# Attention value product split by query half over two PSUM banks, with explicitly managed slots for the transposed probabilities

A Trainium2 kernel in Tile, reviewed for correctness before it was run.

## The reference

~~~python
import math
import jax, jax.numpy as jnp
from jax import lax
import numpy as np
D_MODEL = 1024
BATCH = 1
SEQ = 4096
DEPTH = 1
D_MIX = D_MODEL
D_ATTN = D_MIX // 2
D_POOL = D_MIX - D_ATTN
HEAD_DIM = 64
N_Q_HEADS = D_ATTN // HEAD_DIM
N_KV_HEADS = 2
Q_PER_KV = N_Q_HEADS // N_KV_HEADS
D_KV = N_KV_HEADS * HEAD_DIM
WINDOW = 128
BLOCK = 128
N_BUCKETS = 32
MAX_DISTANCE = 128
POOL_WINDOWS = (2, 4, 8, 16)
N_POOL_GROUPS = len(POOL_WINDOWS)
POOL_GROUP = D_POOL // N_POOL_GROUPS
D_IN = 2 * D_ATTN + 2 * D_KV + 2 * D_POOL
EPS = 1e-6
NEG = -1e30
kernel_name = "hymba_bidir_swa_pool_hybrid"
def rmsnorm(x, g):
    xf = x.astype(jnp.float32)
    y = xf * lax.rsqrt(jnp.mean(xf * xf, axis=-1, keepdims=True) + EPS)
    return (y * g.astype(jnp.float32)).astype(x.dtype)
def t5_bucket(rel):
    nb = N_BUCKETS // 2
    max_exact = nb // 2
    ret = jnp.where(rel > 0, nb, 0)
    n = jnp.abs(rel)
    nf = jnp.maximum(n, 1).astype(jnp.float32)
    large = max_exact + (jnp.log(nf / max_exact) / math.log(MAX_DISTANCE / max_exact)
                         * (nb - max_exact)).astype(jnp.int32)
    large = jnp.minimum(large, nb - 1)
    return ret + jnp.where(n < max_exact, n, large)
def banded_attention(q, k, v, rel_bias, sink):
    B, S = q.shape[0], q.shape[1]
    nb = S // BLOCK
    qb = q.reshape(B, nb, BLOCK, N_KV_HEADS, Q_PER_KV, HEAD_DIM)
    pad = ((0, 0), (BLOCK, BLOCK), (0, 0), (0, 0))
    kp = jnp.pad(k, pad).reshape(B, nb + 2, BLOCK, N_KV_HEADS, HEAD_DIM)
    vp = jnp.pad(v, pad).reshape(B, nb + 2, BLOCK, N_KV_HEADS, HEAD_DIM)
    kw = jnp.concatenate([kp[:, :-2], kp[:, 1:-1], kp[:, 2:]], axis=2)
    vw = jnp.concatenate([vp[:, :-2], vp[:, 1:-1], vp[:, 2:]], axis=2)
    scale = HEAD_DIM ** -0.5
    s = jnp.einsum('bnqkgd,bnskd->bnkgqs', qb, kw).astype(jnp.float32) * scale
    qi = jnp.arange(BLOCK)[:, None]
    kj = jnp.arange(3 * BLOCK)[None, :]
    rel = (kj - BLOCK) - qi
    bias = rel_bias.astype(jnp.float32)[t5_bucket(rel)]
    bias = jnp.transpose(bias, (2, 0, 1)).reshape(N_KV_HEADS, Q_PER_KV, BLOCK, 3 * BLOCK)
    key_pos = jnp.arange(nb)[:, None] * BLOCK - BLOCK + jnp.arange(3 * BLOCK)[None, :]
    valid = (jnp.abs(rel) <= WINDOW)[None] & ((key_pos >= 0) & (key_pos < S))[:, None, :]
    s = jnp.where(valid[None, :, None, None], s + bias[None, None], NEG)
    sk = sink.astype(jnp.float32).reshape(1, 1, N_KV_HEADS, Q_PER_KV, 1, 1)
    m = jnp.maximum(jnp.max(s, axis=-1, keepdims=True), sk)
    p = jnp.exp(s - m)
    p = p / (jnp.sum(p, axis=-1, keepdims=True) + jnp.exp(sk - m))
    o = jnp.einsum('bnkgqs,bnskd->bnqkgd', p.astype(v.dtype), vw)
    return o.reshape(B, S, N_Q_HEADS * HEAD_DIM)
def multiscale_pool(u, pool_w, pool_scale):
    B, S, _ = u.shape
    uf = u.astype(jnp.float32)
    c = jnp.concatenate([jnp.zeros((B, 1, D_POOL), jnp.float32), jnp.cumsum(uf, axis=1)], axis=1)
    t = jnp.arange(S)
    outs = []
    for gi, w in enumerate(POOL_WINDOWS):
        left = w // 2
        right = w - 1 - left
        lo = jnp.maximum(t - left, 0)
        hi = jnp.minimum(t + right + 1, S)
        sl = slice(gi * POOL_GROUP, (gi + 1) * POOL_GROUP)
        cg = c[..., sl]
        mean = (cg[:, hi] - cg[:, lo]) / (hi - lo).astype(jnp.float32)[None, :, None]
        outs.append(mean - uf[..., sl])
    y = jnp.stack(outs, axis=2)
    y = jnp.einsum('bsgc,gcd->bsgd', y, pool_w.astype(jnp.float32)).reshape(B, S, D_POOL)
    return (y * pool_scale.astype(jnp.float32)).astype(u.dtype)
def setup_inputs(seed: int = 0) -> dict:
    key = jax.random.key(seed)
    ks = jax.random.split(key, 10)
    f32 = jnp.float32
    x = jax.random.normal(ks[0], (BATCH, SEQ, D_MODEL), f32)
    pre_norm_g = 1.0 + 0.05 * jax.random.normal(ks[1], (DEPTH, D_MODEL), f32)
    w_in = jax.random.normal(ks[2], (DEPTH, D_MODEL, D_IN), f32) * D_MODEL ** -0.5
    rel_bias = 0.5 * jax.random.normal(ks[3], (N_BUCKETS, N_Q_HEADS), f32)
    attn_sink = 0.5 * jax.random.normal(ks[4], (DEPTH, N_Q_HEADS), f32)
    pool_w = jax.random.normal(ks[5], (DEPTH, N_POOL_GROUPS, POOL_GROUP, POOL_GROUP), f32) * POOL_GROUP ** -0.5
    pool_scale = 1.0 + 0.1 * jax.random.normal(ks[6], (DEPTH, D_POOL), f32)
    w_out = jax.random.normal(ks[7], (DEPTH, D_MIX, D_MODEL), f32) * D_MIX ** -0.5
    post_norm_g = 1.0 + 0.05 * jax.random.normal(ks[8], (DEPTH, D_MODEL), f32)
    return {"x": x, "pre_norm_g": pre_norm_g, "w_in": w_in, "rel_bias": rel_bias,
            "attn_sink": attn_sink, "pool_w": pool_w, "pool_scale": pool_scale,
            "w_out": w_out, "post_norm_g": post_norm_g}
def reference(x, pre_norm_g, w_in, rel_bias, attn_sink, pool_w, pool_scale, w_out, post_norm_g):
    B, S, _ = x.shape
    splits = [D_ATTN, D_ATTN + D_KV, D_ATTN + 2 * D_KV,
              2 * D_ATTN + 2 * D_KV, 2 * D_ATTN + 2 * D_KV + D_POOL]
    for l in range(DEPTH):
        h = rmsnorm(x, pre_norm_g[l])
        proj = jnp.einsum('bsd,de->bse', h, w_in[l])
        q, k, v, g_a, u_p, g_p = jnp.split(proj, splits, axis=-1)
        q = q.reshape(B, S, N_Q_HEADS, HEAD_DIM)
        k = k.reshape(B, S, N_KV_HEADS, HEAD_DIM)
        v = v.reshape(B, S, N_KV_HEADS, HEAD_DIM)
        a = banded_attention(q, k, v, rel_bias, attn_sink[l]) * jax.nn.silu(g_a)
        p = multiscale_pool(u_p, pool_w[l], pool_scale[l]) * jax.nn.silu(g_p)
        mixed = jnp.einsum('bse,ed->bsd', jnp.concatenate([a, p], axis=-1), w_out[l])
        x = x + rmsnorm(mixed, post_norm_g[l])
    return x
_drawn_inputs = setup_inputs
def setup_inputs(seed=0):
    import zlib
    import numpy as np
    out = dict(_drawn_inputs(seed))
    spreads = {}
    factors = {'attn_sink': 8.0}
    for name, (base, spread) in spreads.items():
        noise = np.random.default_rng([zlib.crc32(name.encode()), seed]).standard_normal(out[name].shape)
        drawn = base * np.exp(spread * noise) if base else spread * noise
        out[name] = __import__('jax').numpy.asarray(drawn.astype(out[name].dtype))
    for name, factor in factors.items():
        out[name] = (out[name] * factor).astype(out[name].dtype)
    return out
~~~

## The kernel before

This version passed the check below.

Parts that the change does not touch are left out, as marked.

~~~python
from contextlib import ExitStack
import numpy as np
import concourse.bass as bass
import concourse.tile as tile
from concourse import mybir
from concourse._compat import with_exitstack
F32 = mybir.dt.float32
F16 = mybir.dt.float16
BF16 = mybir.dt.bfloat16
I32 = mybir.dt.int32
AF = mybir.ActivationFunctionType
ALU = mybir.AluOpType
PSUM = bass.MemoryType.PSUM
DRAM = bass.MemoryType.DRAM
P = 128
S = 4096
D = 1024
KT = D // P
T = 512
NM = S // T
NB = S // P
BPM = T // P
NH = 8
PT_BUFS = 3
PN_BUFS = 2
QR = 32
NK = 2 * P + QR
W_BUFS = 6
EPS = 1e-6
NEG = -1e30
NF = 4 * P
FR = 32
A_GP, A_GA, A_U = 0, 4, 8
B_K, B_V, B_Q = 0, 1, 2
SB = 12
O11, O12, O21, O22, OT1, OT2, OT4, OT3 = range(8)
HK = KT // 2
UT = 2 * P
NU = S // UT
H_SCALE = 2.0**9
HALF = 2 * P
X_SQ = 1.0 / (D**0.5 * H_SCALE)
W_SCALE = 2.0**14
QKV_EVAC = 2.0**-13
UP_EVAC = 2.0**-35
GA_SCALE = 2.0**-35
P_SCALE = 2.0**14
@with_exitstack
def hybrid_layer(ctx: ExitStack, tc, io, out):
    nc = tc.nc
    ctx.enter_context(nc.allow_low_precision("float16 pairs that carry a float32"))
    const = ctx.enter_context(tc.tile_pool(name="const", bufs=1))
    comm = ctx.enter_context(tc.tile_pool(name="comm", bufs=2))
    dram = ctx.enter_context(tc.tile_pool(name="dram", bufs=1, space=DRAM))
    gemm = ctx.enter_context(tc.tile_pool(name="gemm", bufs=1, space=PSUM))
    banks = [0]
    def bank(name):
        banks[0] += 1
        return gemm.tile([P, T], F32, name=name, tag=f"acc{banks[0] % 3}")
    g_pre = const.tile([P, KT], F32, name="g_pre")
    nc.sync.dma_start(g_pre, io["g_pre"])
    mhalf = const.tile([P, 1], F32, name="mhalf")
    nc.vector.memset(mhalf, -0.5)
    raw = const.tile([P, W_BUFS, D], F32, name="raw")
    ybig = const.tile([P, 4, D], F32, name="ybig")
    xt = const.tile([P, 3, 2, 2, HK, HALF], F16, name="xt")
    raw16 = raw.rearrange("p s d -> p (s d)").bitcast(F16)
    wb_h = raw16[:, : 6 * D].rearrange("p (j k c) -> p j k c", j=6, k=KT)
    wb_l = raw16[:, 6 * D :].rearrange("p (j k c) -> p j k c", j=6, k=KT)
# ... lines 70 to 74 left out
    sc = const.tile([P, 18], F32, name="sc")
    isc = const.tile([P, 18], F32, name="isc")
    cg = const.tile([P, 8], F32, name="cg")
    usc = const.tile([P, 4], F32, name="usc")
    cga = const.tile([P, 2], F32, name="cga")
    invc = const.tile([P, NH], F32, name="invc")
    negc = const.tile([P, NH], F32, name="negc")
    nsink = const.tile([P, NH], F32, name="nsink")
    rowsc = const.tile([P, KT], F32, name="rowsc")
    sigma = const.tile([P, 1], F32, name="sigma")
    epss = const.tile([P, 1], F32, name="epss")
    psc = const.tile([P, 4], F32, name="psc")
    f_row = dram.tile([NH, 512], F32, name="f_row")
    f_scr = dram.tile([NH, FR + 1, NF], F32, name="f_scr")
    x_scr = dram.tile([NU, P, 2, 2, HK, HALF], F16, name="x_scr")
    rs_scr = dram.tile([NM, T], F32, name="rs_scr")
    yp_scr = dram.tile([NB, P, 4, P], F32, name="yp_scr")
    ga_scr = dram.tile([NB, P, 4, P], F32, name="ga_scr")
    w_scr = dram.tile([8, P, 2, HK, 512], F16, name="w_scr")
    wb_scr = dram.tile([2, P, 2, D], F16, name="wb_scr")
    wq_scr = dram.tile([8, P, 2, 2, 512], F16, name="wq_scr")
    y_scr = dram.tile([NM, 2, P, 2, 2, HK, HALF], F16, name="y_scr")
    def scale_pow(dst, n2, floor, top, op=ALU.add):
        m2 = comm.tile([P, 1], F32, name="m2", tag="m2")
        nc.vector.tensor_reduce(out=m2, in_=n2, axis=mybir.AxisListType.X, op=op)
        m3 = comm.tile([P, 1], F32, name="m3", tag="m3")
# ... lines 101 to 103 left out
        m4 = comm.tile([P, 1], F32, name="m4", tag="m4")
# ... lines 105 to 108 left out
        nc.vector.tensor_scalar(
            out=m4.bitcast(I32), in0=m4.bitcast(I32), scalar1=23, scalar2=None,
            op0=ALU.logical_shift_left,
        )
# ... lines 113 to 117 left out
    with ExitStack() as actx:
        pa = actx.enter_context(tc.tile_pool(name="pa", bufs=2))
        pa1 = actx.enter_context(tc.tile_pool(name="pa1", bufs=1))
        psa = actx.enter_context(tc.tile_pool(name="psa", bufs=2, space=PSUM))
        ones16 = pa1.tile([P, P], BF16, name="ones16")
        nc.vector.memset(ones16, 1.0)
        ones32 = pa1.tile([P, P], F32, name="ones32")
        nc.vector.memset(ones32, 1.0)
        wa = pa1.tile([P, 3, 2, 7 * HK, HALF], F16, name="wa")
        cbig = pa1.tile([P, 8, T], F32, name="cbig")
        edge = pa1.tile([P, 4, 16], F32, name="edge")
        pw = pa1.tile([P, 4, P], F32, name="pw")
        wsq = pa1.tile([P, 18], F32, name="wsq")
        osq = pa1.tile([P, KT], F32, name="osq")
# ... lines 132 to 134 left out
        E = mybir.EngineType
# ... lines 136 to 140 left out
        def first_use():
            nc.scalar.activation(pa1.tile([P, 1], F32, name="dummya"), mhalf, AF.Silu)
        def x_load(b):
            nc.sync.dma_start(ybig[:, b], io["x"][b * P : (b + 1) * P, :])
        def x_square(b, eng=None, src=None):
            junk = pa.tile([P, D], BF16, name=f"jk{b}", tag="sq")
            m, i = divmod(b, BPM)
            if i == 0:
                rs_t[m] = pa.tile([P, 2, BPM], F32, name=f"ssq{m}", tag="ssq")
# ... lines 150 to 188 left out
        XB, WB, YB = (2, 1, 0), (0, 2, 1), (1, 0, 2)
# ... lines 190 to 195 left out
        PLACE = {
# ... lines 197 to 199 left out
        def x_nat(b):
            xn_t[b] = pa.tile([P, D], F32, name=f"xn{b}", tag="xn")
# ... lines 202 to 206 left out
        def rs_spread(m):
            rb_t[m] = pa1.tile([P, T], F32, name=f"rb{m}", tag="rb")
# ... lines 209 to 249 left out
        gg = pa.tile([P, KT, P], BF16, name="gg", tag="yt")
# ... lines 251 to 262 left out
        def raw_put(key):
# ... lines 264 to 268 left out
            if raw_wait:
                raw_load(*raw_wait.pop(0))
        def raw_load(key, src):
            if raw_free:
# ... lines 273 to 282 left out
        def w_fold(si):
            nc.vector.tensor_tensor(out=raw_k(si), in0=raw_k(si), in1=gb, op=ALU.mult)
        def w_fold_act(si, part):
            for k in range(4 * part, 4 * part + 4):
                nc.scalar.activation(
# ... lines 288 to 291 left out
        def u_prod(j, half):
            wt = raw_of(("u", j))
            pp = psa.tile([P, 4, P], F32, name=f"wup{j}_{half}", tag="wup", bufs=3)
# ... lines 295 to 308 left out
        def w_square_raw(si):
            t = pa.tile([P, 2, T], F32, name=f"sq{si}", tag="gp", bufs=3)
# ... lines 311 to 314 left out
        def w_norm_raw(si, of):
            first = of not in n2_t
            if first:
                n2_t[of] = psa.tile([P, 2, P], F32, name=f"n2_{of}", tag="n2")
# ... lines 319 to 324 left out
        def w_square(si):
            junk = pa.tile([P, D], BF16, name=f"wj{si}", tag="sq")
            nc.scalar.activation(junk, raw_of(si), AF.Square, accum_out=wsq[:, si : si + 1])
        def norm_prod(name, rhs):
            n2_t[name] = psa.tile([P, KT], F32, name=f"n2_{name}", tag="n2")[:, : rhs.shape[1]]
# ... lines 330 to 468 left out
        def row_load():
            row_t["b"] = pa1.tile([32, NH], F32, name="rbias")
            nc.sync.dma_start(row_t["b"], io["rel_bias"])
            row_t["o"] = pa.tile([32, 512], F32, name="onehot", tag="yt")
            nc.sync.dma_start(row_t["o"], io["onehot"])
        def row_prod():
            row_t["p"] = psa.tile([NH, 512], F32, name="fp", tag="wup", bufs=3)
            nc.tensor.matmul(row_t["p"], row_t["b"], row_t["o"], start=True, stop=True)
        def row_keep():
            row_t["s"] = pa.tile([NH, 512], F32, name="fs", tag="yt")
# ... lines 479 to 486 left out
        def small_loads():
            row_t["sk"] = pa1.tile([P, NH], F32, name="sk")
# ... lines 489 to 492 left out
            row_t["m"] = pa1.tile([P, 3 * P], F32, name="mask")
# ... lines 494 to 552 left out
        def out_square(k):
            junk = pa.tile([P, D], BF16, name=f"oj{k}", tag="sq")
# ... lines 555 to 618 left out
        def u_tile(m, n):
            if (m, n) not in u_t:
                u_t[m, n] = pa.tile([P, 2, T + 16], F32, name=f"u{m}_{n}", tag="u", bufs=3)
            return u_t[m, n]
        def g_tile(m, n):
            if (m, n) not in g_t:
                g_t[m, n] = pa.tile([P, 2, T], F32, name=f"gp{m}_{n}", tag="gp", bufs=3)
            return g_t[m, n]
        def ga_tile(*key):
            if key not in s_t:
                s_t[key] = pa.tile(
# ... lines 630 to 660 left out
        def pool_tile(m, j):
# ... lines 662 to 665 left out
            for lv in range(j + 1):
                n -= 1 << lv
                nxt = pa.tile([P, T + 16], F32, name=f"ws{m}_{j}_{lv}", tag="ws")
# ... lines 669 to 683 left out
            if m == NM - 1 and j > 1:
                t = pa.tile([P, D], F32, name=f"yt{m}_{j}", tag="xn")[:, :T]
            else:
                t = pa.tile([P, T], F32, name=f"yt{m}_{j}", tag="yt")
# ... lines 688 to 713 left out
        def warm_up():
            junk = psa.tile([P, 512], F32, name="warm", tag="wup", bufs=3)
            for n in range(6):
                nc.tensor.matmul(junk, ones16, gg[:, :4], start=(n == 0), stop=(n == 5))
        def weight(si, a, k, slot=None):
            g, r = divmod(si, 4)
            n, c = divmod(r, 2)
# ... lines 721 to 762 left out
        QU, QP, QG = 2, 0, 1
        STEPS = (
# ... lines 765 to 768 left out
        def product(m, op, q):
            name, slot, what = STEPS[op]
            if what == "p1":
                acc_t[m, q, "a"] = gemm.tile([P, 2, HALF], F32, name=f"ch{m}_{q}", tag=f"acc{q}")
            elif what == "c11":
                acc_t[m, q, "b"] = psa.tile(
                    [P, 2, HALF], F32, name=f"pb{m}_{q}", tag="wup", bufs=3
                )
            elif what == "c22":
                acc_t[m, q, "a"] = gemm.tile([P, 2, HALF], F32, name=f"cl{m}_{q}", tag=f"acc{q}")
# ... lines 779 to 797 left out
        def dest(m, q, n, h):
# ... lines 799 to 803 left out
            return ga_tile(m, n, h).rearrange("p (c t) -> p c t", c=2)
        def join(m, q, b, part, n, h):
            c = cbig[:, c_t[m, q, part]].rearrange("p (c t) -> p c t", c=2)
            nc.vector.tensor_tensor(
# ... lines 808 to 811 left out
        def silus(m, q, n, h, src):
            for i in range(2):
# ... lines 814 to 816 left out
                )
        def gates(m, q, part, n, h):
            silus(m, q, n, h, cbig[:, c_t[m, q, part]].rearrange("p (c t) -> p c t", c=2))
            c_free.append(c_t.pop((m, q, part)))
# ... lines 821 to 825 left out
        def plain_ga(m, n, h):
            ga_bank[n, h] = acc = (
                psa.tile([P, 2, HALF], F32, name=f"pg{n}{h}", tag="wup", bufs=3) if n
                else gemm.tile([P, 2, HALF], F32, name=f"pg{n}{h}", tag=f"acc{QG}")
# ... lines 830 to 882 left out
        SLOT = 5.2
        PT = 2.62
        OP = 3 * PT
        MACRO = 7 * OP
# ... lines 887 to 1173 left out
    pb = ctx.enter_context(tc.tile_pool(name="pb", bufs=2, reuse_waits="tile"))
    pb1 = ctx.enter_context(tc.tile_pool(name="pb1", bufs=1, reuse_waits="tile"))
    ps_s = ctx.enter_context(tc.tile_pool(name="ps_s", bufs=1, space=PSUM, reuse_waits="tile"))
    ps_o = ctx.enter_context(tc.tile_pool(name="ps_o", bufs=1, space=PSUM, reuse_waits="tile"))
    wo = {
        o: pb1.tile([P, 2, HK, 512], F16, name=f"wo{o}")
# ... lines 1180 to 1182 left out
    RK = 4 * UT
    k_all = pb1.tile([P, 2, RK], F16, name="k_all")
    wq_b = pb1.tile([P, 3, 2, 2, HK, P], F16, name="wq_b")
    p_all = pb1.tile([P, 4, 3 * P], F32, name="p_all")
    q_t, v_t = {}, {}
    def rb(b):
        return NB - 1 - b
    def ru(u):
        return NU - 1 - u
    def x_slot(m, name):
# ... lines 1193 to 1232 left out
    s_bank = [ps_s.tile([P, 2, 512], F32, name=f"s{i}") for i in range(2)]
    def scores(b, half):
        u, tl = b // 2, rb(b) % 2 * P
        kbs = keys(b)
        first = (rb(b) - 1 + kbs[0]) * P
        if 0 < b < NB - 2:
            parts = [(QR * r, QR, QR * r, QR * r + NK) for r in range(P // QR)]
        else:
            parts = [(0, P, 0, len(kbs) * P)]
        s_t[b, half] = s_bank
        for jj in range(2):
            for n, (qi, ki) in enumerate(((0, 0), (1, 0), (0, 1))):
                for r0, nr, lo, hi in parts:
                    k0 = (first + lo) % RK
                    cut = min(hi, lo + RK - k0)
                    for c0, c1, kc in ((lo, cut, k0), (cut, hi, 0)):
                        for gg in range(2 * (c1 > c0)):
                            a = slice(64 * gg, 64 * gg + 64)
                            nc.tensor.matmul(
                                s_bank[jj][r0 : r0 + nr, gg, c0:c1],
                                q_t[u, half][a, qi, jj, tl + r0 : tl + r0 + nr],
                                k_all[a, ki, kc : kc + c1 - c0], start=(n == 0 and c0 == lo),
                                stop=(n == 2 and c1 == hi), skip_group_check=True,
                            )
    def logits(b, half, i):
        kbs = keys(b)
        nk, lo, j0 = len(kbs) * P, kbs[0] * P, 2 * half
        if i == 0:
            nm_t[b, half] = pb.tile([P, 4], F32, name=f"nm{b}_{half}", tag="nm")
            den_t[b, half] = pb.tile([P, 4], F32, name=f"den{b}_{half}", tag="den")
            rd_t[b, half] = pb.tile([P, 2, 4], F32, name=f"rd{b}_{half}", tag="rd")
            p_t[b, half] = p_all
        jj, gg = divmod(i, 2)
        hh, h = 2 * gg + jj, 4 * gg + j0 + jj
        nc.vector.tensor_tensor_reduce(
            out=p_t[b, half][:, hh, :nk], in0=s_t[b, half][jj][:, gg, :nk],
            in1=bias[:, h, lo : lo + nk], scale=negc[:, h : h + 1], scalar=nsink[:, h : h + 1],
            op0=ALU.add, op1=ALU.min, accum_out=nm_t[b, half][:, hh : hh + 1],
        )
    def exps(b, half, i):
        nk = len(keys(b)) * P
        jj, gg = divmod(i, 2)
        hh = 2 * gg + jj
        p = p_t[b, half]
# ... lines 1277 to 1290 left out
    def denominators(b, half):
        den, rd = den_t.pop((b, half)), rd_t[b, half]
        nc.vector.tensor_tensor(out=den, in0=den, in1=rd[:, 1], op=ALU.add)
        nc.vector.reciprocal(rd[:, 0], den)
        nc.vector.tensor_scalar(
            out=rd[:, 0], in0=rd[:, 0], scalar1=P_SCALE, scalar2=None, op0=ALU.mult
        )
    def prob_view(b, half):
        nk = len(keys(b)) * P
        return pn_t[b, half][:, : 8 * nk].rearrange("p (v h k) -> p v h k", v=2, h=4)
    def probs(b, half, i):
        nk = len(keys(b)) * P
        if i == 0:
            pn_t[b, half] = pb.tile(
                [P, 2 * 4 * 3 * P], F16, name=f"pn{b}_{half}", tag="pn", bufs=PN_BUFS
            )
        nc.scalar.activation(
            prob_view(b, half)[:, 0, i], p_t[b, half][:, i, :nk], AF.Copy,
            scale=rd_t[b, half][:, 0, i : i + 1],
        )
    def rests(b, half, i):
        nk = len(keys(b)) * P
        pn4 = prob_view(b, half)
        nc.vector.scalar_tensor_tensor(
            out=pn4[:, 1, i], in0=p_t[b, half][:, i, :nk], scalar=rd_t[b, half][:, 0, i : i + 1],
            in1=pn4[:, 0, i], op0=ALU.mult, op1=ALU.subtract,
        )
    def turn(b, half):
        kbs = keys(b)
        t = pb.tile([P, 2 * 4 * 3, P], F16, name=f"pt{b}_{half}", tag="pt", bufs=PT_BUFS)
        t4 = t[:, : 8 * len(kbs), :]
        nc.sync.dma_start(t4, pn_t[b, half][:, : 8 * len(kbs) * P], transpose=True)
        pt[b, half] = t4.rearrange("p (v g j k) q -> p v g j k q", v=2, g=2, j=2)
    starts = []
    def softmax(b, half, t):
        starts.append(t)
        due(t + 2.8, sinks, b, half)
        due(t + 3.25, sink_exps, b, half)
        for i in range(4):
            due(t + 0.1 + 0.67 * i, logits, b, half, i)
# ... lines 1331 to 1340 left out
    def settled(entries):
# ... lines 1342 to 1344 left out
        last, taken, done = {}, {}, []
        for t, n, fn, args in sorted(entries, key=lambda s: s[:2]):
            if fn in on_dve + on_act + others:
                spans = ()
                if fn is gain11:
                    spans = ((0.05, 4.45, 4.45, 1),)
                elif fn in on_dve:
                    spans = ((0.05, 4.2, 2.85, 2), (0.05, 4.45, 4.45, 1), (0.05, 7.0, 7.0, 99))
                elif fn is rescale:
                    spans = ((-0.6, 6.4, 6.4, 99),)
                elif fn is store_sum:
                    spans = ()
                elif fn in on_act:
                    spans = ((0.75, 3.5, 3.3, 1), (0.75, 6.4, 6.4, 99))
                elif fn is rest_kq and args[-1] is nc.vector:
                    spans = ((0.05, 4.45, 4.45, 1), (0.05, 7.0, 7.0, 99))[args[1] :]
                else:
                    spans = ((3.8, 7.0, 7.0, 99),)
                for i, s in enumerate(starts):
                    for j, (a, b, c, most) in enumerate(spans):
                        n_in = taken.get((i, j, c), 0)
                        if s + a < t < s + b and n_in < most:
                            t = max(t, s + c)
                            taken[i, j, c] = n_in + 1
                            break
                if fn is gate:
                    key = args[0] // 2
                elif fn in (keep_q, rest_q):
                    key = "q"
                elif fn is rest_kq and args[-1] is nc.vector:
                    key = args[:2]
                elif fn in (keep_kq, rest_kq, q_join, q_join3, q_keep):
# ... lines 1377 to 1381 left out
                if fn in (mean, rescale, add_x, store_sum):
                    key = ("end",) + args
                    if fn is mean:
                        t = max(t, last[args[0]] + 0.01)
                    else:
                        t = max(t, last[key] + {rescale: 1.6, add_x: 1.2, store_sum: 4.6}[fn])
                    if fn is store_sum:
                        t = clear(t, 7.0)
                    last[key] = t
# ... lines 1391 to 1395 left out
            elif fn in (load_x, load_ga, pool_in):
                t = clear(t, 4.0 if fn is load_x else 1.0)
            done.append((t, n, fn, args))
        return done
    kv_t = {}
    def proj_k(u, i):
        kv_t[u] = gemm.tile([P, 2, UT], F32, name=f"kv{u}", tag=f"acc{i}")
        project_t(kv_t[u][:, 0], B_K, x_half(u))
    def proj_v(u):
        x = x_half(u)
        av = kv_t[u][:, 1].rearrange("p (b d) -> p b d", b=2)
        for i in range(2):
            n = 0
            for k in range(KT):
                for a, w in ((0, 0), (0, 1), (1, 0)):
                    nc.tensor.matmul(
                        av[:, i], x[:, k // HK, a, k % HK, i * P : (i + 1) * P],
                        wkv[:, w, B_V, k, :],
# ... lines 1414 to 1416 left out
    def k_part(u, i):
        ts = slice(ru(u) * UT % RK, ru(u) * UT % RK + UT)
        return k_all[:, i, ts]
    def v_acc(u):
# ... lines 1421 to 1425 left out
    def keep_v(u):
        v_t[u] = pb.tile([P, 2, 2, P], F16, name=f"vv{u}", tag="v", bufs=3)
        split_h(v_t[u][:, 0], v_acc(u))
    def rest_v(u):
        split_l(v_t[u][:, 0], v_t[u][:, 1], v_acc(u))
        kv_t.pop(u)
    def q_acc(key, bank):
        kv_t[key] = gemm.tile([P, 2, UT], F32, name="aq" + "_".join(map(str, key)), tag=f"acc{bank}")
        return kv_t[key]
    def q_terms(acc, x, slot, first, last):
        w, n = wq(slot), 0
        for k in range(HK):
            for wi, xi in ((0, 0), (1, 0), (0, 1)):
                for jj in range(2):
                    nc.tensor.matmul(
                        acc[:, jj], w[:, wi, jj, k, :], x[:, xi, k, :],
                        start=(first and n == 0), stop=(last and n > 3 * 2 * HK - 3),
                        skip_group_check=True,
                    )
                    n += 1
# ... lines 1446 to 1449 left out
    def q_tile(u, half):
        q_t[u, half] = pb.tile([P, 2, 2, UT], F16, name=f"q{u}_{half}", tag=f"q{half}", bufs=1)
# ... lines 1452 to 1454 left out
    def rest_q(u, half, key):
        q = q_t[u, half]
        split_l(q[:, 0], q[:, 1], kv_t.pop(key))
    def keep_kq(u, half, m, i):
        nc.scalar.copy(q_tile(u, half)[:, 0], kq[m, i])
    def rest_kq(u, half, m, i, eng=nc.gpsimd):
        q = q_t[u, half]
        eng.tensor_tensor(out=q[:, 1], in0=kq.pop((m, i)), in1=q[:, 0], op=ALU.subtract)
    Q_STEPS = {
        "p1": ("X", 0, 0), "p2": ("X", 1, 1), "p6": ("Y", 0, 4), "p5": ("Y", 1, 2),
        "p3": ("Z", 0, 3), "p7": ("Z", 1, 5), "p4": ("W", 1, 6),
    }
    kq = {}
    def q_product(m, what, bank, onto=None):
        name, i, slot = Q_STEPS[what]
        acc = q_acc((m, what), bank) if onto is None else kv_t[m, onto]
        q_terms(acc, x_slot(m, name)[:, i], slot, onto is None, True)
    def q_keep(m):
        kq[m, 1] = pb.tile([P, 2, UT], F32, name=f"kq1_{m}", tag="kq1", bufs=1)
        nc.scalar.mul(kq[m, 1], kv_t[m, "p1"], QKV_EVAC)
    def q_join(m, what, i, o):
        if o == 2 and what == "p5":
            kq[m, 2] = pb.tile([P, 2, UT], F32, name=f"kq2_{m}", tag="kq2", bufs=1)
# ... lines 1478 to 1481 left out
    def q_join3(m):
        acc = kv_t[m, "p3"]
        nc.vector.scalar_tensor_tensor(
            out=acc, in0=kq[m, 2], scalar=1.0 / QKV_EVAC, in1=acc, op0=ALU.mult, op1=ALU.add
        )
    ga_t, o_t = {}, {}
    def load_ga(b):
        ga_t[b] = pb.tile([P, 4, P], F32, name=f"gb{b}", tag="gb", bufs=1)
        nc.sync.dma_start(ga_t[b], ga_scr[rb(b)])
    def values(b):
        kbs = keys(b)
        o_ps = o_t[b] = ps_o.tile([P, 4, P], F32, name=f"o{b}", tag="o")
        last = 3 * len(kbs) - 1
        for half in range(2):
            n = 0
            for i, kb in enumerate(kbs):
                ku, kt = divmod(rb(b) - 1 + kb, 2)
                v = v_t[ru(ku)]
                for vi, pi in ((0, 0), (1, 0), (0, 1)):
                    for g in range(2):
                        a = slice(64 * g, 64 * g + 64)
                        nc.tensor.matmul(
                            o_ps[a, 2 * half : 2 * half + 2], v[:, vi, kt, a],
                            pt[b, half][:, pi, g, :, i, :], start=(n == 0), stop=(n == last),
                        )
                    n += 1
    def gate(b):
        at[b] = pb.tile([P, 4, P], F32, name=f"at{b}", tag="at")
        nc.vector.scalar_tensor_tensor(
            out=at[b], in0=o_t.pop(b), scalar=cga[:, 0:1], in1=ga_t.pop(b), op0=ALU.mult,
            op1=ALU.mult,
        )
    at, yf, y_t, mo_t, z_t, ss_t, xr_t, rs_t = {}, {}, {}, {}, {}, {}, {}, {}
    def spare16(tile, start, n):
        return tile.rearrange("p a k c -> p (a k c)")[:, start : start + n]
    def spare32(tile, i):
        return spare16(tile, 2 * D * i, 2 * D).bitcast(F32)
    def high(u, name, f):
        if u:
            tag = {"12": "s1"}.get(name, name)
            y = pb.tile([P, 4, 2, P], F16, name=f"y{name}_{u}", tag=f"y{tag}", bufs=1)
# ... lines 1523 to 1533 left out
    def a11(u):
        return at[2 * u + 1]
    def a21(u):
        return at[2 * u]
    def a12(u):
        return yf[u, 1]
# ... lines 1540 to 1543 left out
    def pool_in(u, i):
        yf[u, i] = pb.tile([P, 4, P], F32, name=f"yf{i}_{u}", tag=f"yf{i}", bufs=1)
        nc.sync.dma_start(yf[u, i], yp_scr[rb(2 * u + i)])
    def sum1(u):
        yf[u, 2] = pb.tile([P, 4, P], F32, name=f"s1_{u}", tag="s1", bufs=1)
# ... lines 1549 to 1564 left out
    LO, HI = slice(0, 512), slice(512, D)
    last_z = {}
    def last_product(i, name, o, c, first):
        if first:
            n = {(1, 0): 0, (1, 1): 2, (0, 0): 1}.get((i, c))
            last_z[i, c] = (
                gemm.tile([P, 512], F32, name=f"z{i}{c}", tag=f"acc{n}") if n is not None
# ... lines 1572 to 1575 left out
        for k in range(HK):
            for yi, wi in ((0, 0), (0, 1), (1, 0)):
                nc.tensor.matmul(
                    last_z[i, c], y[:, k, yi, :], wo[o][:, wi, k, :],
                    start=(first and n == 0), stop=(not first and n == 3 * HK - 1),
                    skip_group_check=True,
                )
                n += 1
# ... lines 1584 to 1588 left out
    def last_square(i, c):
        junk = pb.tile([P, 512], BF16, name=f"jkz{i}{c}", tag="junk", bufs=1)
# ... lines 1591 to 1594 left out
    def product(u, name, o, tag, acc=None):
        y = y_t.pop((u, name))
        if acc is None:
            z_t[u, tag] = gemm.tile([P, 512], F32, name=f"m{name}_{u}", tag=f"acc{tag}")
# ... lines 1599 to 1607 left out
    def open_unit(u):
        if u > 1:
            mo_t[u] = [pb.tile([P, D], F32, name=f"mo{u}_0", tag="mo0", bufs=2)]
# ... lines 1611 to 1614 left out
        ss_t[u] = pb.tile([P, 4], F32, name=f"ss{u}", tag="ss")
    def begin(u, bank=0):
        open_unit(u)
        nc.scalar.copy(mo_t[u][0][:, HI], z_t[u, bank])
    def open_second(u):
        mo_t[u].append(pb.tile([P, D], F32, name=f"mo{u}_1", tag="mo1", bufs=1))
    def square(u, i, c, bank=None):
        junk = pb.tile([P, 512], BF16, name=f"jkb{u}_{i}{c}", tag="junk", bufs=1)
        src = mo_t[u][i][:, (LO, HI)[c]] if bank is None else z_t[u, bank]
        nc.scalar.activation(
            junk, src, AF.Square, scale=2.0**-5, accum_out=ss_t[u][:, 2 * i + c : 2 * i + c + 1]
        )
    def gain11(u, bank=0):
        nc.vector.tensor_tensor(
            out=mo_t[u][0][:, LO], in0=z_t[u, bank], in1=gpost[:, LO], op=ALU.mult
        )
    def gain(u, i, cs, eng=nc.gpsimd):
        mo = mo_t[u][i][:, cs]
        eng.tensor_tensor(out=mo, in0=mo, in1=gpost[:, cs], op=ALU.mult)
    def add(u, dst, src, bank):
        (i, c), (k, e) = dst, src
        mo = mo_t[u]
        nc.vector.tensor_tensor(out=mo[i][:, c], in0=z_t[u, bank], in1=mo[k][:, e], op=ALU.add)
    def load_xr(u, i):
        b = 2 * u + 1 - i
        xr_t[b] = spare32(wb_h, b - 1) if b else spare32(wb_l, 0)
        nc.sync.dma_start(xr_t[b], io["x"][rb(b) * P : (rb(b) + 1) * P, :])
    def mean(u, i):
        ss = ss_t[u]
        ms = pb.tile([P, 1], F32, name=f"ms{u}_{i}", tag="ms")
# ... lines 1645 to 1648 left out
        rs_t[u, i] = pb.tile([P, 1], F32, name=f"rs{u}_{i}", tag="rs")
# ... lines 1650 to 1658 left out
    def add_x(u, i):
        b = rb(2 * u + 1 - i)
        nc.gpsimd.dma_start(mo_t[u][i], io["x"][b * P : (b + 1) * P, :], accum_op=ALU.add)
    def store_sum(u, i):
        b = rb(2 * u + 1 - i)
        nc.sync.dma_start(out[b * P : (b + 1) * P, :], mo_t[u][i])
    def store(u, i, cs):
        b = 2 * u + 1 - i
        nc.sync.dma_start(out[rb(b) * P : (rb(b) + 1) * P, cs], xr_t[b][:, cs])
    def load_wo(o):
        nc.sync.dma_start(wo[o], w_scr[o])
    now = [0.0]
    dummy = pb1.tile([P, 1], F32, name="dummy")
    def pe(us, fn, *args):
        due(now[0], fn, *args)
        now[0] += us
        return now[0]
    free = [0.0, 0.0]
    def visit(b, half):
        now[0] = max(now[0], free[0])
        t = max(pe(1.1, scores, b, half), free[1])
        softmax(b, half, t)
        free[:] = t + 2.9, t + 7.9
    def do_kv(u, i=2, late=0.0, k_high=0.0, k_low=0.5):
        pe(2.6, proj_k, u, i)
        t = pe(2.8, proj_v, u)
        due(t - 2.8 + late + k_high, keep_k, u)
        due(t - 2.8 + late + k_low, rest_k, u)
        due(t + late, keep_v, u)
        due(t + 0.5 + late, rest_v, u)
    def do_q(u, half, i):
        t = pe(5.3, proj_q, u, half, i)
        due(t, keep_q, u, half, (u, half))
        due(t + 0.6, rest_q, u, half, (u, half))
    def attend(b):
        t = pe(2.1, values, b)
        due(t, gate, b)
        if b % 2:
            pair(t + 0.8, b // 2, "11", a11)
        else:
            if b == NB - 2:
                sums(b // 2, t + 6.0, 4.0)
            else:
                sums(b // 2, t + 3.9)
    M = 2.6
    def mix_p1(u, f):
        due(pe(M, product, u, "11", O11, f), begin, u, f)
    def mix_p4(u, f):
        pe(M, product, u, "22", OT4, f)
    def mix_p2(u, f):
        t = pe(M, product, u, "12", O21, f, True)
        due(t, square, u, 0, 0, f)
        due(t + 0.1, gain11, u, f)
    def mix_p6(u, f):
        due(pe(M, product, u, "s2", OT2, f), add, u, (0, HI), (0, HI), f)
    def mix_p7(u, f, f4):
        t = pe(M, product, u, "s3", OT3, f)
        due(t - 0.1, open_second, u)
        due(t, add, u, (1, HI), (0, HI), f)
# ... lines 1718 to 1720 left out
    def mix_p5(u, f):
        t = pe(M, product, u, "s1", OT1, f)
        due(t, add, u, (1, HI), (1, HI), f)
        due(t + 0.7, square, u, 1, 1)
        due(t + 1.4, gain, u, 1, HI)
        finish(u, 1, t + 4.0)
    def mix_p3(u, f):
        t = pe(M, product, u, "s4", O22, f, True)
        due(t, add, u, (0, HI), (0, HI), f)
        due(t + 0.7, square, u, 0, 1)
# ... lines 1731 to 1748 left out
    due(3.1, load_ga, NB - 1)
    for n, o in enumerate((O11, O21, OT2, OT4)):
        due((4.0, 9.0, 32.0, 40.0)[n], load_wo, o)
    for slot in (4, 5, 6):
# ... lines 1753 to 1757 left out
    do_q(u, 1, 1)
    due(pe(2.6, q_product, 1, "p1", 0), q_keep, 1)
    due(now[0], load_x, 1, "Y")
    visit(NB - 1, 1)
# ... lines 1762 to 1766 left out
    now[0] += 0.9
    attend(NB - 1)
    due(now[0] + 1.0, load_ga, NB - 2)
    visit(NB - 2, 1)
# ... lines 1771 to 1774 left out
    for m in range(1, NM):
        ua, ub = NU - 2 * m, NU - 1 - 2 * m
        visit(2 * ua + 1, 0)
        if m > 1:
            mix_p5(ua + 2, 0)
            turn_12(ua + 1, now[0] + 0.1)
            mix_p1(ua + 1, 1)
            mix_p3(ua + 2, 0)
        else:
            due(now[0], load_wo, OT3)
            mix_p1(ua + 1, 1)
            due(pe(M, q_product, m, "p6", 2), q_join, m, "p6", 1, 1)
        attend(2 * ua + 2)
        due(now[0] + 2.0, load_ga, 2 * ua + 1)
        visit(2 * ua + 1, 1)
        mix_p2(ua + 1, 1)
        if m > 1:
            due(now[0], load_x, m, "Z")
            due(pe(M, q_product, m, "p1", 0), q_keep, m)
            due(pe(M, q_product, m, "p6", 2), q_join, m, "p6", 1, 1)
        visit(2 * ua, 0)
        quads_in(ua, now[0] + 9.0 * (m == 1))
        if m == 1:
            due(now[0], load_wo, OT1)
            due(now[0] + 4.0, load_wo, O22)
        t = pe(M, q_product, m, "p2", 0, "p1")
        due(t, keep_q, ub, 0, (m, "p1"))
        due(t + 0.6, rest_q, ub, 0, (m, "p1"))
        def rest_of_12():
            t = pe(M, q_product, m, "p3", 1)
            due(t, q_join3, m)
            due(t + 0.7, keep_q, ub, 1, (m, "p3"))
            due(t + 1.3, rest_q, ub, 1, (m, "p3"))
        if m > 1:
            mix_p6(ua + 1, 1)
        due(pe(M, q_product, m, "p5", 2), q_join, m, "p5", 1, 2)
        if m == 1:
            mix_p6(ua + 1, 0)
        attend(2 * ua + 1)
        due(now[0] + 2.0, load_ga, 2 * ua)
        visit(2 * ua, 1)
        due(now[0] + 5.0, load_x, m, "W")
        rest_of_12()
        mix_p4(ua + 1, 0)
        turn_22(ua, now[0])
        mix_p7(ua + 1, 2, 0)
        visit(2 * ub + 1, 0)
        mix_p5(ua + 1, 1)
        turn_12(ua, now[0] + 0.1)
        mix_p1(ua, 0)
        mix_p3(ua + 1, 1)
        attend(2 * ua)
        due(now[0] + 2.0, load_ga, 2 * ub + 1)
        visit(2 * ub + 1, 1)
        due(now[0] + 4.5, load_x, m + 1, "X")
        do_kv(ub - 1, 2, 0.0, 0.7, 1.9)
        mix_p2(ua, 0)
        visit(2 * ub, 0)
        quads_in(ub, now[0])
        t = pe(M, q_product, m, "p7", 1)
        due(t, q_join, m, "p7", 2, 2)
        due(t + 2.0, load_x, m + 1, "Y")
        mix_p6(ua, 0)
        mix_p4(ua, 2)
        attend(2 * ub + 1)
        due(now[0] + 2.0, load_ga, 2 * ub)
        visit(2 * ub, 1)
        kq_eng = nc.vector if m + 1 == NM else nc.gpsimd
        due(now[0], keep_kq, ub - 1, 1, m, 2)
        due(now[0] + 0.6, rest_kq, ub - 1, 1, m, 2, kq_eng)
        t = pe(M, q_product, m, "p4", 1, "p7")
        due(t, q_join, m, "p7", 1, 1)
        due(t + 0.7, keep_kq, ub - 1, 0, m, 1)
        due(t + 1.3, rest_kq, ub - 1, 0, m, 1, kq_eng)
        if m + 1 < NM:
            do_kv(ub - 2, 0, 0.0, 1.2, 1.9)
            turn_22(ub, now[0])
            mix_p7(ua, 1, 2)
    plan[:] = settled(plan)
    z = now[0]
    V, G = nc.vector, nc.gpsimd
# ... lines 1856 to 1870 left out
    def ending(u, i, tm, tr, split=False):
        at_(tm, mean, u, i)
        if u > 1:
# ... lines 1874 to 1876 left out
            return
        for n, cs in enumerate((LO, HI) if split else (slice(0, D),)):
            at_(tr + 0.7 * n, residual, u, i, cs)
            at_(tr + 1.3 + 0.7 * n, store, u, i, cs)
# ... lines 1881 to 1884 left out
    at_(6.3, product, 1, "11", O11, 0)
    at_(8.9, product, 2, "s4", O22, 1, True)
    at_(11.5, values, 2)
    at_(13.6, scores, 1, 1)
    at_(14.7, product, 1, "22", OT4, 2)
    at_(17.3, product, 1, "12", O21, 0, True)
    at_(19.9, scores, 0, 0)
    at_(20.8, product, 1, "s2", OT2, 1)
    at_(23.4, product, 1, "s3", OT3, 0)
    at_(26.0, scores, 0, 1)
    at_(26.9, product, 1, "s1", OT1, 1)
    at_(29.5, values, 1)
    at_(31.6, product, 1, "s4", O22, 1, True)
    at_(34.2, last_product, 1, "22", O21, 0, True)
    at_(36.8, last_product, 1, "22", O22, 1, True)
    at_(39.4, last_product, 0, "12", O21, 0, True)
    at_(42.0, last_product, 0, "12", O22, 1, True)
    at_(44.6, values, 0)
    at_(45.9, last_product, 0, "11", O11, 0, False)
    at_(48.5, last_product, 0, "11", O12, 1, False)
# ... lines 1905 to 1970 left out
    E = mybir.EngineType
# ... lines 1972 to 1992 left out
def kernel(x, pre_norm_g, w_in, rel_bias, attn_sink, pool_w, pool_scale, w_out, post_norm_g):
# ... lines 1994 to 2022 left out
    io = {
        n: nc.dram_tensor(f"in_{n}", a.shape, mybir.dt.from_np(a.dtype), kind="ExternalInput").ap()
        for n, a in arrays.items()
    }
    out = nc.dram_tensor("out_0", (S, D), F32, kind="ExternalOutput").ap()
# ... lines 2028 to 2032 left out
~~~

## The change

Each 64-query half of a 128-query block sees only 2.5 of its three key blocks, so the value product can skip the masked quarter blocks. The change gives each query half its own PSUM bank and runs the shared key blocks with all 128 rows. The two leftover 64-row pieces run as a pair in opposite row halves of the PE array. To let one matmul stream all four heads of a KV group, the transposed probabilities move into one tile `pt_all` with three slots, and the gate is split by query half to match. Edge blocks and the first and last blocks keep the old path.

~~~diff
--- before.py
+++ after.py
@@ -21,8 +21,9 @@
 NB = S // P
 BPM = T // P
 NH = 8
 PT_BUFS = 3
+QH = 64
 PN_BUFS = 2
 QR = 32
 NK = 2 * P + QR
 W_BUFS = 6
@@ -1314,12 +1315,14 @@
         nc.vector.scalar_tensor_tensor(
             out=pn4[:, 1, i], in0=p_t[b, half][:, i, :nk], scalar=rd_t[b, half][:, 0, i : i + 1],
             in1=pn4[:, 0, i], op0=ALU.mult, op1=ALU.subtract,
         )
+    pt_all = pb1.tile([P, PT_BUFS, 2 * 4 * 3, P], F16, name="pt_all")
+    pt_free, slot_t = list(range(PT_BUFS)), {}
     def turn(b, half):
         kbs = keys(b)
-        t = pb.tile([P, 2 * 4 * 3, P], F16, name=f"pt{b}_{half}", tag="pt", bufs=PT_BUFS)
-        t4 = t[:, : 8 * len(kbs), :]
+        slot_t[b, half] = pt_free.pop(0)
+        t4 = pt_all[:, slot_t[b, half], : 8 * len(kbs), :]
         nc.sync.dma_start(t4, pn_t[b, half][:, : 8 * len(kbs) * P], transpose=True)
         pt[b, half] = t4.rearrange("p (v g j k) q -> p v g j k q", v=2, g=2, j=2)
     starts = []
     def softmax(b, half, t):
@@ -1487,9 +1490,43 @@
     ga_t, o_t = {}, {}
     def load_ga(b):
         ga_t[b] = pb.tile([P, 4, P], F32, name=f"gb{b}", tag="gb", bufs=1)
         nc.sync.dma_start(ga_t[b], ga_scr[rb(b)])
-    def values(b):
+    def values_cut(b, bank):
+        o_ps = ps_o.tile([P, 4, P], F32, name=f"o{b}", tag="o")
+        p_ps = gemm.tile([P, 512], F32, name=f"ob{b}", tag=f"acc{bank}")
+        o_lo = o_ps.rearrange("p h q -> p (h q)")[:, : 4 * QH].rearrange("p (h q) -> p h q", q=QH)
+        o_hi = p_ps[:, : 4 * QH].rearrange("p (h q) -> p h q", q=QH)
+        s0, s1 = sorted(s01 := [slot_t[b, half] for half in range(2)])
+        o_t[b] = o_lo, o_hi, s01 != [s0, s1]
+        p = pt_all[:, s0 : s1 + 1 : s1 - s0].rearrange(
+            "p s (v g j k) q -> p v g s j k q", v=2, g=2, j=2
+        )
+        terms = ((0, 0), (1, 0), (0, 1))
+        lo, hi, whole = slice(0, QH), slice(QH, P), slice(0, P)
+        groups = (
+            [(0, n, kb, whole) for n in range(3) for kb in (0, 1)]
+            + [(1, n, kb, whole) for n in range(3) for kb in (1, 2)],
+            [c for n in range(3) for c in ((0, n, 2, lo), (1, n, 0, hi))],
+        )
+        begun = set()
+        for part, cuts in enumerate(groups):
+            for m, (side, n, kb, rows) in enumerate(cuts):
+                ku, kt = divmod(rb(b) - 1 + kb, 2)
+                vi, pi = terms[n]
+                for g in range(2):
+                    a = slice(64 * g, 64 * g + 64)
+                    nc.tensor.matmul(
+                        (o_lo, o_hi)[side][a], v_t[ru(ku)][rows, vi, kt, a],
+                        p[rows, pi, g, :, :, kb, (lo, hi)[side]],
+                        start=(side, g) not in begun, stop=(part == 1 and m >= len(cuts) - 2),
+                        skip_group_check=True,
+                    )
+                    begun.add((side, g))
+    def values(b, bank=None):
+        pt_free.extend(slot_t[b, half] for half in range(2))
+        if bank is not None:
+            return values_cut(b, bank)
         kbs = keys(b)
         o_ps = o_t[b] = ps_o.tile([P, 4, P], F32, name=f"o{b}", tag="o")
         last = 3 * len(kbs) - 1
         for half in range(2):
@@ -1504,14 +1541,27 @@
                             o_ps[a, 2 * half : 2 * half + 2], v[:, vi, kt, a],
                             pt[b, half][:, pi, g, :, i, :], start=(n == 0), stop=(n == last),
                         )
                     n += 1
+    def gated(b, o, hi, ho, qs):
+        nc.vector.scalar_tensor_tensor(
+            out=at[b][:, ho, qs], in0=o[:, hi], scalar=cga[:, 0:1], in1=ga_t[b][:, ho, qs],
+            op0=ALU.mult, op1=ALU.mult,
+        )
+    def gate_side(b, side):
+        if side:
+            at[b] = pb.tile([P, 4, P], F32, name=f"at{b}", tag="at")
+        qs = (slice(0, QH), slice(QH, P))[side]
+        hs = [slice(0, 4)], [slice(0, 4)]
+        if o_t[b][2]:
+            hs = [slice(0, 2), slice(2, 4)], [slice(2, 4), slice(0, 2)]
+        for hi, ho in zip(*hs):
+            gated(b, o_t[b][side], hi, ho, qs)
     def gate(b):
+        if isinstance(o_t[b], tuple):
+            return gate_side(b, 0)
         at[b] = pb.tile([P, 4, P], F32, name=f"at{b}", tag="at")
-        nc.vector.scalar_tensor_tensor(
-            out=at[b], in0=o_t.pop(b), scalar=cga[:, 0:1], in1=ga_t.pop(b), op0=ALU.mult,
-            op1=ALU.mult,
-        )
+        gated(b, o_t[b], slice(0, 4), slice(0, 4), slice(0, P))
     at, yf, y_t, mo_t, z_t, ss_t, xr_t, rs_t = {}, {}, {}, {}, {}, {}, {}, {}
     def spare16(tile, start, n):
         return tile.rearrange("p a k c -> p (a k c)")[:, start : start + n]
     def spare32(tile, i):
@@ -1689,10 +1739,12 @@
     def do_q(u, half, i):
         t = pe(5.3, proj_q, u, half, i)
         due(t, keep_q, u, half, (u, half))
         due(t + 0.6, rest_q, u, half, (u, half))
-    def attend(b):
-        t = pe(2.1, values, b)
+    def attend(b, bank=None):
+        t = pe(2.1 if bank is None else 1.8, values, b, bank)
+        if bank is not None:
+            due(t, gate_side, b, 1)
         due(t, gate, b)
         if b % 2:
             pair(t + 0.8, b // 2, "11", a11)
         else:
@@ -1783,9 +1835,9 @@
         else:
             due(now[0], load_wo, OT3)
             mix_p1(ua + 1, 1)
             due(pe(M, q_product, m, "p6", 2), q_join, m, "p6", 1, 1)
-        attend(2 * ua + 2)
+        attend(2 * ua + 2, 2 if m > 1 else None)
         due(now[0] + 2.0, load_ga, 2 * ua + 1)
         visit(2 * ua + 1, 1)
         mix_p2(ua + 1, 1)
         if m > 1:
@@ -1809,9 +1861,9 @@
             mix_p6(ua + 1, 1)
         due(pe(M, q_product, m, "p5", 2), q_join, m, "p5", 1, 2)
         if m == 1:
             mix_p6(ua + 1, 0)
-        attend(2 * ua + 1)
+        attend(2 * ua + 1, 0 if m > 1 else None)
         due(now[0] + 2.0, load_ga, 2 * ua)
         visit(2 * ua, 1)
         due(now[0] + 5.0, load_x, m, "W")
         rest_of_12()
@@ -1822,9 +1874,9 @@
         mix_p5(ua + 1, 1)
         turn_12(ua, now[0] + 0.1)
         mix_p1(ua, 0)
         mix_p3(ua + 1, 1)
-        attend(2 * ua)
+        attend(2 * ua, 2)
         due(now[0] + 2.0, load_ga, 2 * ub + 1)
         visit(2 * ub + 1, 1)
         due(now[0] + 4.5, load_x, m + 1, "X")
         do_kv(ub - 1, 2, 0.0, 0.7, 1.9)
@@ -1835,9 +1887,9 @@
         due(t, q_join, m, "p7", 2, 2)
         due(t + 2.0, load_x, m + 1, "Y")
         mix_p6(ua, 0)
         mix_p4(ua, 2)
-        attend(2 * ub + 1)
+        attend(2 * ub + 1, 0)
         due(now[0] + 2.0, load_ga, 2 * ub)
         visit(2 * ub, 1)
         kq_eng = nc.vector if m + 1 == NM else nc.gpsimd
         due(now[0], keep_kq, ub - 1, 1, m, 2)
~~~

## The check

The check is the build for the chip, then a run in the instruction-level simulator with its race detector on. The run must end, and the outputs must be finite and agree with the reference within bounds. The ways it can end:

A. it passes
B. a data race: two accesses to the same memory (SBUF, PSUM or DRAM) that nothing orders, a PSUM bank conflict among them
C. a semaphore race: a wait that different increments can meet, or an increment or clear that is not ordered with a wait and can change what the wait sees
D. deadlock or hang: instructions wait on each other for ever, whether the build finds the cycle, the simulator stops, or the run times out
E. NaN or inf turns up in an output or on the way
F. wrong values: finite, but they differ from the reference by more than the check allows
G. a read of memory that was never written or still holds another tile's data, or an access out of bounds
H. the build refuses the kernel: no space, an operand or instruction that the hardware rules do not allow, or a check of the builder such as low-precision accumulation
I. the chip stops the program with an error

## The review, before the run

**Which keys are dropped.** The window keeps kj from q to q+256. Queries 0..63 reach kj 319, which is blocks 0 and 1 and rows 0..63 of block 2. Queries 64..127 start at kj 64, which is rows 64..127 of block 0 and then blocks 1 and 2. `groups` lists exactly these pieces, and the dropped probabilities are masked. Three key blocks are assumed. The loop uses the cut for b = 28 down to 3, all interior, while 31, 30, 29, 2, 1 and 0 take the old path.

**Slots of `pt_all`.** `pt_free.pop(0)` would raise on an empty list. `attend(b)` always comes after `visit(b-1, 0)` and before `visit(b-1, 1)`, so at most (b,0), (b,1) and (b-1,0) are live, which is three. The FIFO gives (0,1), (2,0), (1,2) and repeats. The pair (2,0) yields the slice `0:3:2`, two entries in swapped order. The flag `s01 != [s0, s1]` is then true, and `gate_side` maps columns 0..1 to heads 2..3 and back. A refilled slot is a write to `pt_all` after the matmul reads of it, both visible to Tile. The size is 3 × 6144 bytes per partition, as before.

**Shapes.** The output is [64, 4, 64] and the moving operand [K, 2, 2, 64], both 256 columns. Differing free shapes are already accepted: `warm_up` writes a [P, 512] tile from `gg[:, :4]`. Stationary and moving operands share `rows`, so a 64-row piece starts at partition 0 or 64 in both.

**PSUM flags.** `begun` sets start once per (side, g). A start clears its own bank on its own two quadrants, so the four groups do not touch each other. Each then gets six whole matmuls and three half-row ones. Stop falls on m = 4 and m = 5, the last of each side. All 256 columns that are read were written. Side 0 uses only low row tiles and side 1 only high ones, in different banks, so opposite row tiles never share a bank.

**Borrowed `acc` banks.** There are still eight banks: three gemm, four score, one output. Tiles accumulated across steps are the risk.
- `attend(2 * ua + 2, 2 …)`: acc0 holds p5/p3 and acc1 holds p1 until p2. acc2 last held the earlier p4, consumed around `mix_p7`.
- `attend(2 * ua + 1, 0 …)`: "p2" has finished onto "p1" in acc0, and `keep_q`/`rest_q` are its last readers. They wait for nothing in this value product.
- `attend(2 * ua, 2)`: acc2 held `mix_p7(ua + 1, 2, 0)`. acc0 holds p1, which `mix_p2(ua, 0)` still needs, and is left alone.
- `attend(2 * ub + 1, 0)`: acc0 held p6. acc1 holds "p7" for "p4" and acc2 holds p4 for `mix_p7`; both are left alone.

No borrowed bank holds an open accumulation. A late reader delays the new tile without making a cycle, as long as neither it nor anything queued ahead of it on its engine waits, directly or through other work, for this value product or for work queued behind it on PE.

**Gate.** `due(t, gate_side, b, 1)` is queued before `gate` at the same t, and `settled` only moves `gate` later. So `at[b]` exists before side 0 uses it, and acc is freed early. Both sides together cover all heads and queries. Keeping entries in `ga_t` and `o_t` affects only Python dictionaries; the release of `gb` follows its accessors.

**Plan shift.** Each cut attend is 0.3 µs shorter. One such chain is `turn_12(ua + 1, …)` before `mix_p2(ua + 1, 1)`, now about 8.0 µs apart. The shown delays in `settled` end 6.4 to 7.0 µs after the softmax start, against about 10.7 for the product. `values` still follows both of its turns, because the distance from a block's second softmax to its `values` contains no attend of changed length.

**Least trusted place.** The stepped slice and seven-way view of `pt_all` in `values_cut`, for builder support and for overlap tracking of a strided two-slot read. Ordinary strided access patterns can express it, with three free dimensions and steps below 2^15.

A 86, B 3, C 0.5, D 3, E 0.5, F 3, G 1, H 2.5, I 0.5.

Forecast: A

## The result

The version passed the check.

## An earlier try

An earlier version of this change deadlocked:

~~~text
DeadlockException: Deadlock detected!
Tile ob28_7360 (needed by I-7373, InstMatmult from kernel.py::1518) is waiting for a slot of tag 'acc0' of pool 'gemm' (bufs=1); all of that tag's slots are held by m11_14_7304.
Tile gb27_7485 (needed by I-7486, InstDMACopy from kernel.py::1493) is waiting for a slot of tag 'gb' of pool 'pb' (bufs=1); all of that tag's slots are held by gb28_7163.
If the tiles on a line above must be live at the same time, raise bufs= for their tag or give some of them another tag.
  line 2076, in kernel: with tile.TileContext(nc, schedule_with_timeline_sim=True) as tc:
~~~

From that version to this one:

~~~diff
--- before.py
+++ after.py
@@ -1536,35 +1536,37 @@
                 v = v_t[ru(ku)]
                 for vi, pi in ((0, 0), (1, 0), (0, 1)):
                     for g in range(2):
                         a = slice(64 * g, 64 * g + 64)
                         nc.tensor.matmul(
                             o_ps[a, 2 * half : 2 * half + 2], v[:, vi, kt, a],
                             pt[b, half][:, pi, g, :, i, :], start=(n == 0), stop=(n == last),
                         )
                     n += 1
+    def gated(b, o, hi, ho, qs):
+        nc.vector.scalar_tensor_tensor(
+            out=at[b][:, ho, qs], in0=o[:, hi], scalar=cga[:, 0:1], in1=ga_t[b][:, ho, qs],
+            op0=ALU.mult, op1=ALU.mult,
+        )
+    def gate_side(b, side):
+        if side:
+            at[b] = pb.tile([P, 4, P], F32, name=f"at{b}", tag="at")
+        qs = (slice(0, QH), slice(QH, P))[side]
+        hs = [slice(0, 4)], [slice(0, 4)]
+        if o_t[b][2]:
+            hs = [slice(0, 2), slice(2, 4)], [slice(2, 4), slice(0, 2)]
+        for hi, ho in zip(*hs):
+            gated(b, o_t[b][side], hi, ho, qs)
     def gate(b):
+        if isinstance(o_t[b], tuple):
+            return gate_side(b, 0)
         at[b] = pb.tile([P, 4, P], F32, name=f"at{b}", tag="at")
-        o, ga = o_t.pop(b), ga_t.pop(b)
-        parts = [(o, slice(0, 4), slice(0, 4), slice(0, P))]
-        if isinstance(o, tuple):
-            hs = [slice(0, 4)], [slice(0, 4)]
-            if o[2]:
-                hs = [slice(0, 2), slice(2, 4)], [slice(2, 4), slice(0, 2)]
-            parts = [
-                (o[side], hi, ho, qs)
-                for side, qs in ((1, slice(QH, P)), (0, slice(0, QH))) for hi, ho in zip(*hs)
-            ]
-        for o_part, hi, ho, qs in parts:
-            nc.vector.scalar_tensor_tensor(
-                out=at[b][:, ho, qs], in0=o_part[:, hi], scalar=cga[:, 0:1], in1=ga[:, ho, qs],
-                op0=ALU.mult, op1=ALU.mult,
-            )
+        gated(b, o_t[b], slice(0, 4), slice(0, 4), slice(0, P))
     at, yf, y_t, mo_t, z_t, ss_t, xr_t, rs_t = {}, {}, {}, {}, {}, {}, {}, {}
     def spare16(tile, start, n):
         return tile.rearrange("p a k c -> p (a k c)")[:, start : start + n]
     def spare32(tile, i):
         return spare16(tile, 2 * D * i, 2 * D).bitcast(F32)
     def high(u, name, f):
         if u:
             tag = {"12": "s1"}.get(name, name)
             y = pb.tile([P, 4, 2, P], F16, name=f"y{name}_{u}", tag=f"y{tag}", bufs=1)
@@ -1734,18 +1736,20 @@
         due(t - 2.8 + late + k_low, rest_k, u)
         due(t + late, keep_v, u)
         due(t + 0.5 + late, rest_v, u)
     def do_q(u, half, i):
         t = pe(5.3, proj_q, u, half, i)
         due(t, keep_q, u, half, (u, half))
         due(t + 0.6, rest_q, u, half, (u, half))
     def attend(b, bank=None):
         t = pe(2.1 if bank is None else 1.8, values, b, bank)
+        if bank is not None:
+            due(t, gate_side, b, 1)
         due(t, gate, b)
         if b % 2:
             pair(t + 0.8, b // 2, "11", a11)
         else:
             if b == NB - 2:
                 sums(b // 2, t + 6.0, 4.0)
             else:
                 sums(b // 2, t + 3.9)
     M = 2.6
@@ -1865,19 +1869,19 @@
         rest_of_12()
         mix_p4(ua + 1, 0)
         turn_22(ua, now[0])
         mix_p7(ua + 1, 2, 0)
         visit(2 * ub + 1, 0)
         mix_p5(ua + 1, 1)
         turn_12(ua, now[0] + 0.1)
         mix_p1(ua, 0)
         mix_p3(ua + 1, 1)
-        attend(2 * ua, 0)
+        attend(2 * ua, 2)
         due(now[0] + 2.0, load_ga, 2 * ub + 1)
         visit(2 * ub + 1, 1)
         due(now[0] + 4.5, load_x, m + 1, "X")
         do_kv(ub - 1, 2, 0.0, 0.7, 1.9)
         mix_p2(ua, 0)
         visit(2 * ub, 0)
         quads_in(ub, now[0])
         t = pe(M, q_product, m, "p7", 1)
         due(t, q_join, m, "p7", 2, 2)
~~~

## Why

The borrowed `acc` banks carried the most risk, and the earlier try shows where the margin lies.

**The earlier try.** In the first trip m is 1, `ua` is 14, and `attend(2 * ua, 0)` is block 28, the first block to take the cut path. In code order, `mix_p1(ua, 0)` first writes `m11_14` in acc0. Then `attend` asks for `ob28` in acc0. Only later does `mix_p2(ua, 0)` run `product(u, "12", O21, f, True)`; with `acc` set it allocates no tile, and `square` and `gain11` read `z_t[u, bank]` after it.

So `m11_14` is the holder and still has uses behind the waiter, `ob28`. The tag has one slot, and the message names exactly this pair. The `gb` line follows from it: `gb28` is loaded first and read by the gate of block 28, which needs `ob28`. `gb27` is asked for after that and waits for `gb28`.

The message does not list which uses kept `m11_14` alive, nor why `mix_p2` could not go ahead of the waiting matmul. The first comes from the code. For the second, PE issue order is one possible reason, but nothing printed shows it.

**The bank now.** `attend(2 * ua, 2)` borrows acc2. Its previous tile comes from `mix_p7(ua + 1, 2, 0)`, which is earlier in code, and the next shown user is `do_kv(ub - 1, 2, …)`, which is later. The other three cut calls were already present in the earlier try, but that try stopped on the first cut block. Their safety therefore rests on the passing build and run. At each of them the parked sums lie in banks other than the borrowed one: "p7" waiting for "p4" in acc1, for example, and `mix_p4(ua, 2)` waiting for `mix_p7(ua, 1, 2)` in acc2.

**Accumulation flags.** Each (side, g) group gets six whole-row matmuls and three half-row ones, and `start=(side, g) not in begun` fires once. The two sides lie in different banks and the two g values in different quadrants, so no start clears another group's bits. Had both sides shared one bank, side 1's start would have cleared side 0's bits before the half-row pieces, and the first of side 0's pieces would have overwritten its partial sum. The Trainium skill's PSUM page states this rule. That variant was not run.

**Slots.** Before `values(b)` the live halves are at most (b,0), (b,1) and (b−1,0), as many as the three entries of `pt_free`. The pairs are (0,1) for block 31, (2,0) for 30, (1,2) for 29, then the cycle repeats. The pair (2,0) falls on blocks 30, 27, 24 and so on. Of the 26 cut blocks, 28 down to 3, nine need the swap. `s01 != [s0, s1]` catches them, and `gate_side` maps columns 0–1 to heads 2–3. Without it those nine blocks would exchange heads, giving finite wrong values (not run). The free list acts while the code is traced. At run time the refill waits for earlier reads because both are accesses to `pt_all`, and the race detector raised nothing.

**Gate.** `gate_side(b, 1)` creates `at[b]` and is queued before `gate` at the same time. The sort key `s[:2]` keeps that order. Reversed, side 0 would look up a missing `at[b]`.

**Not settled.** The bank change and the split gate went in together. The message points at the bank. Whether acc2 with the single gate would have built is not run, nor is the split gate with acc0.

## On a chip

The pass does not show how the paired half-row matmuls overlap on the array. The Trainium skill's PSUM page says different row tiles may not write one bank and quadrant at once, and the code keeps the two halves in different banks. Whether the shorter value product saves time on a chip is not shown.

## The review in hindsight

The forecast was right. The step that decided it was the bank-by-bank account of open accumulations, above all "acc0 holds p1, which `mix_p2(ua, 0)` still needs, and is left alone". That is the very conflict on which the earlier try deadlocked, and the review found it from code order alone.

The slot cycle with its swapped pair and the count of start flags were also worked out with numbers and stand.

One sentence is too wide: "Side 0 uses only low row tiles and side 1 only high ones" is true only of the half-row pieces in the second list of `groups`. The six whole-row matmuls of each (side, g) group use all 128 rows. The conclusion survives for the half-row pieces, because the two sides write different banks throughout.

The stepped view of `pt_all`, named as the least trusted place, was accepted by the build and gave right values. The thinner margin was the choice of `bank` in each `attend` call.

## What to carry to other kernels

When a new tile borrows a tag with one slot, list for each call site the tile that holds the slot and its last use in code order, including later steps that accumulate onto it without allocating. If that last use comes after the borrower, the build can deadlock, as the earlier try did on acc0. A second wait in the same message may only follow from the first, as `gb27` did, so trace both before raising any `bufs`. When two accumulation groups that each begin with a start are open together, give each its own bank or quadrant, since a start clears the bits over the whole bank in the quadrants it writes.
